# A change to a kernel

A Trainium2 kernel in raw Bass. Each change is traced through the code before it is run; then its result is given, and at the end why.

## The inputs

From the reference program:

~~~python
D_MODEL = 2048
BATCH = 1
SEQ = 512
DEPTH = 1
D_PLE = 256
RMS_EPS = 1e-6
POOL_WINDOWS = (2, 4, 8, 16)
N_POOL_GROUPS = 4
POOL_GROUP_DIM = 128
D_POOL = N_POOL_GROUPS * POOL_GROUP_DIM
N_HEADS = 12
QK_NOPE_DIM = 128
QK_ROPE_DIM = 64
QK_HEAD_DIM = QK_NOPE_DIM + QK_ROPE_DIM
V_HEAD_DIM = 128
Q_LORA_RANK = 512
KV_LORA_RANK = 512
D_ATTN = N_HEADS * V_HEAD_DIM
ROPE_THETA = 10000.0
Q_BLOCK = 128
D_MIX = D_POOL + D_ATTN
D_IN = D_POOL + Q_LORA_RANK + KV_LORA_RANK + QK_ROPE_DIM
PEER_HEADS = 8
PEER_N_KEYS = 128
PEER_N_EXPERTS = PEER_N_KEYS * PEER_N_KEYS
PEER_TOPK = 16
PEER_HALF_DIM = 128
PEER_QUERY_DIM = 2 * PEER_HALF_DIM
PEER_TOKEN_CHUNK = 128
PEER_V_SCALE = 0.5
kernel_name = "hymba_pool_mla_peer_block"
_drawn_inputs = setup_inputs
def setup_inputs(seed: int = 0) -> dict:
    key = jax.random.key(seed)
    ks = jax.random.split(key, 24)
    f32 = jnp.float32
    nrm = lambda k, shape, sc: jax.random.normal(k, shape, f32) * sc
    gain = lambda k, shape: 1.0 + 0.02 * jax.random.normal(k, shape, f32)
    L = DEPTH
    return {
        "x": jax.random.normal(ks[0], (BATCH, SEQ, D_MODEL), f32),
        "p": jax.random.normal(ks[1], (DEPTH, BATCH, SEQ, D_PLE), f32),
        "positions": jnp.broadcast_to(jnp.arange(SEQ, dtype=jnp.int32), (BATCH, SEQ)),
        "mix_norm_g": gain(ks[2], (L, D_MODEL)),
        "w_in": nrm(ks[3], (L, D_MODEL, D_IN), D_MODEL ** -0.5),
        "pool_w": nrm(ks[4], (L, N_POOL_GROUPS, POOL_GROUP_DIM, POOL_GROUP_DIM), POOL_GROUP_DIM ** -0.5),
        "pool_scale": gain(ks[5], (L, D_POOL)),
        "q_norm_g": gain(ks[6], (L, Q_LORA_RANK)),
        "w_uq": nrm(ks[7], (L, Q_LORA_RANK, N_HEADS * QK_HEAD_DIM), Q_LORA_RANK ** -0.5),
        "kv_norm_g": gain(ks[8], (L, KV_LORA_RANK)),
        "w_ukv": nrm(ks[9], (L, KV_LORA_RANK, N_HEADS * (QK_NOPE_DIM + V_HEAD_DIM)), KV_LORA_RANK ** -0.5),
        "w_o": nrm(ks[10], (L, D_MIX, D_MODEL), D_MIX ** -0.5),
        "ffn_norm_g": gain(ks[11], (L, D_MODEL)),
        "peer_wq": nrm(ks[12], (L, D_MODEL, PEER_HEADS * PEER_QUERY_DIM), D_MODEL ** -0.5),
        "peer_sub_keys": nrm(ks[13], (L, PEER_HEADS, 2, PEER_N_KEYS, PEER_HALF_DIM), PEER_HALF_DIM ** -0.5),
        "peer_u": nrm(ks[14], (L, PEER_N_EXPERTS, D_MODEL), D_MODEL ** -0.5),
        "peer_v": nrm(ks[15], (L, PEER_N_EXPERTS, D_MODEL), PEER_V_SCALE),
        "ple_norm_g": gain(ks[16], (L, D_MODEL)),
        "ple_w_gate": nrm(ks[17], (L, D_MODEL, D_MODEL), D_MODEL ** -0.5),
        "ple_w_proj": nrm(ks[18], (L, D_PLE, D_MODEL), D_PLE ** -0.5),
        "final_norm_g": gain(ks[19], (D_MODEL,)),
    }
def setup_inputs(seed=0):
    import zlib
    import numpy as np
    out = dict(_drawn_inputs(seed))
    spreads = {}
    factors = {'pool_scale': 18.488,
     'q_norm_g': 5.738,
     'kv_norm_g': 4.477,
     'ple_norm_g': 64.0,
     'final_norm_g': 8.472,
     'ffn_norm_g': 5.907}
    for name, (base, spread) in spreads.items():
        noise = np.random.default_rng([zlib.crc32(name.encode()), seed]).standard_normal(out[name].shape)
        drawn = base * np.exp(spread * noise) if base else spread * noise
        out[name] = __import__('jax').numpy.asarray(drawn.astype(out[name].dtype))
    for name, factor in factors.items():
        out[name] = (out[name] * factor).astype(out[name].dtype)
    return out
~~~

## The kernel

This version passes the check below. Parts that the changes do not touch are left out, as marked.

~~~python
from contextlib import ExitStack
import concourse.bass as bass
import numpy as np
from concourse import mybir
F32 = mybir.dt.float32
F32R = mybir.dt.float32r
BF16 = mybir.dt.bfloat16
U32 = mybir.dt.uint32
I32 = mybir.dt.int32
ALU = mybir.AluOpType
ACT = mybir.ActivationFunctionType
AX = mybir.AxisListType
P = 128
T = 512
D = 2048
DC = D // P
TC = T // P
EPS = 1e-6
HEADS = 12
LC = 512 // P
# ... lines 21 to 27 left out
TD = 352
TCD = TD // P + 1
TK = 32
# ... lines 31 to 55 left out
C_GAIN = 512
G_MIX, G_FFN, G_PLE, G_FIN, G_Q, G_KV, G_POOL = (C_GAIN + o for o in (0, 16, 32, 48, 64, 68, 72))
N_GAIN = 76
# ... lines 59 to 71 left out
def build_block(nc, x_t, p_t, positions, gains, consts, rope_cols, pool_inv, w_in, pool_w, w_head, w_v,
                w_o, w_q, keys, u_t, u_rows, v, w_proj, w_gate, out_t):
    ctx = ExitStack()
    with ctx:
# ... lines 76 to 78 left out
        def at(name, offset, shape, dtype=F32):
            return nc.alloc_sbuf_tensor_at(name, shape, dtype, offset=base + offset)
        K = 1024
# ... lines 82 to 84 left out
        h_at, one, two, rest = 40 * K, 72 * K, 136 * K, 200 * K
# ... lines 86 to 93 left out
        ident = at("ident", rest, [P, P])
        iota = at("iota", rest + 512, [P, P])
        ones = at("ones", rest + K, [P, P])
        ident_b = at("ident_b", rest + K + 512, [P, P], BF16)
        mask_b = at("mask_b", rest + K + 768, [P, P], BF16)
        gain = at("gain", rest + 2 * K, [P, N_GAIN])
# ... lines 100 to 104 left out
        rinv = at("rinv", rest + 3 * K, [P, T])
        table = at("table", rest + 5 * K, [P, T])
        acc = table
        x_rows = at("x_rows", rest + 7 * K, [P, D])
# ... lines 109 to 114 left out
        rinv_col = at("rinv_col", rest + 17 * K + 512, [P, 4])
# ... lines 116 to 183 left out
        x_rows_b = at("x_rows_b", one + 32 * K - 256, [P, D])
        row_acc_b = x_rows_b
        stage_b = [at("stage_b0", rest + 5 * K, [P, 4, P]), at("stage_b1", one + 60 * K, [P, 4, P])]
        raw_b = [at(f"raw_b{s}", one + (56 + 4 * s) * K - 256, [P, 8, P]) for s in range(2)]
        row = [at(f"row{i}", o, [P, D]) for i, o in enumerate((8 * K, 24 * K, one + 40 * K - 256, one + 48 * K - 256))]
        pt = at("pt", one + 40 * K - 256, [P, 2, T])
        pt_hi = at("pt_hi", one + 44 * K - 256, [P, 2, T], F32R)
# ... lines 191 to 196 stand in the diff
        bank = [ctx.enter_context(nc.psum_tensor(f"bank{i}", [P, T], F32)) for i in range(8)]
        def sem(name):
            return ctx.enter_context(nc.semaphore(name))
        raw_loaded = [sem(f"raw_loaded{s}") for s in range(2)]
# ... lines 201 to 215 left out
        stat_sum, stat_var, stat_std, stat_inv = (sem(f"stat_{n}") for n in ("sum", "var", "std", "inv"))
# ... lines 217 to 248 left out
        acc_step = sem("acc_step")
# ... lines 250 to 282 left out
        dots_gelu, mix_ready = sem("dots_gelu"), sem("mix_ready")
        acc_turned, acc_added = sem("acc_turned"), sem("acc_added")
        p_in = sem("p_in")
        p_hi, p_ready = sem("p_hi"), sem("p_ready")
        x3_hi_ready, x3_ready, h3_sq = (sem(f"x3_{n}") for n in ("hi", "ready", "sq"))
# ... lines 288 to 293 stand in the diff
        ROPE_STEPS = 11
        ACC = DC + 1
        def a_slot(m, par):
            return m if m or not par else GROUP
        def head_block(j):
            return j if j < HEAD_HALF else j - HEAD_HALF + 8
        def chunk(tensor, n):
            if isinstance(n, int):
                return tensor[:, n, :]
            return tensor[:, bass.ds(n, 1), :].rearrange("p a t -> p (a t)")
# ... lines 304 to 321 left out
        def place(u, slot, rows=False):
            if slot == 0 and (U_SPARE <= u < U_HOME if isinstance(u, int) else rows):
# ... lines 324 to 329 left out
        def _(sp):
            def load_unit(u, halves, parts=(0, 1)):
                for s in parts:
                    if not isinstance(u, int) or u > 0:
# ... lines 334 to 350 left out
            sp.dma_start(gain[:, :], gains).then_inc(small_in, 16)
# ... lines 352 to 355 left out
            sp.dma_start(ident[:, :], consts[:, C_IDENT:C_IDENT + P]).then_inc(const_in, 16)
# ... lines 357 to 362 left out
            sp.dma_start(pos_i[:, :], positions.to_broadcast([P, T])).then_inc(const_in, 16)
# ... lines 364 to 440 left out
            peer_group(N_GROUPS - 2, 0)
            sp.wait_ge(row_done, 2 * ALL_ROWS)
            sp.dma_start(pt[:, :, :], p_t).then_inc(p_in, 16)
            peer_group(N_GROUPS - 1, 1, last=True)
            for n in range(2):
# ... lines 446 to 453 stand in the diff
        def _(pe):
            def passes(out, blk, slot, m_hi, m_lo, first, last):
                pe.matmul(out, w_hi[slot][:, blk, :], m_hi, start=first, stop=False)
                pe.matmul(out, w_hi[slot][:, blk, :], m_lo, start=False, stop=False)
# ... lines 458 to 460 left out
            def unit(u, slot, out, x_hi, x_lo, before=None, quarter_done=None):
                for b in range(16):
# ... lines 463 to 466 left out
                    mm = passes(out, b, slot, x_hi(b), x_lo(b), b == 0, b == 15)
                    if b == 15:
                        mm.then_inc(weights_used, 1)
# ... lines 470 to 475 left out
            def unit_x1(u, slot, k, **more):
                unit(u, slot, bank[k][:, :], all_x1(x1_hi), all_x1(x1_lo), **more)
            def unit_x2(u, slot, k, **more):
                unit(u, slot, bank[k][:, :], all_x1(x2_hi), all_x1(x2_lo), **more)
            def unit_dense(u, slot, k, **more):
                unit(u, place(u, slot, rows=True), bank[k][:, 0:TD], dense_x2(x2_hi), dense_x2(x2_lo), **more)
            def in_unit(u, slot):
                if not isinstance(u, int) or u >= 6:
# ... lines 484 to 487 left out
            def x_sum(quarter):
                if quarter == 1:
                    pe.wait_ge(x_added, 2)
                    pe.matmul(bank[7][:, :], ones[:, :], x_acc[0][:, :], start=True, stop=False)
                    pe.matmul(bank[7][:, :], ones[:, :], x_acc[1][:, :], start=False, stop=True).then_inc(stat_sum, 1)
# ... lines 493 to 498 left out
            def latent_sum(i):
                pe.wait_ge(lat_sq, i + 1)
                pe.wait_ge(stat_var, i + 1)
                for c in range(LC):
                    mm = pe.matmul(bank[7][:, :], ones[:, :], sq_l[:, c, :], start=(c == 0), stop=(c == LC - 1))
                mm.then_inc(stat_sum, 1)
# ... lines 505 to 514 left out
            def project(part, u, slot, out, lat):
                for c in range(LC):
# ... lines 517 to 519 left out
                    mm = passes(out[:, :], blk, slot, l_hi[lat][:, c, :], l_lo[lat][:, c, :], c == 0, c == LC - 1)
                mm.then_inc((q_done, r_done, weights_used)[part], 1)
# ... lines 522 to 532 left out
            def turn_probs(hd, t):
# ... lines 534 to 539 left out
                for c in range(t + 1):
                    mm = pe.transpose(out[:, c * P:(c + 1) * P], prob[:, t * (t + 1) // 2 + c, :], ident[:, :])
                mm.then_inc(turned, 1)
            def mix_head(hd, par):
# ... lines 544 to 546 left out
                for c in range(TC):
                    mm = pe.matmul(bank[6][:, c * P:T], v_h[par][:, c, :], prob_t[:, c, c * P:T],
                                   start=(c == 0), stop=(c == TC - 1))
                mm.then_inc(mixed, 1)
# ... lines 551 to 571 left out
            def values(n):
                slot = (U_V + n) % 2
                for t in range(TC):
# ... lines 575 to 580 left out
                    for c in range(LC):
# ... lines 582 to 587 left out
                        mm = pe.matmul(out, l_lo[1][:, c, ts], hi_c, start=False, stop=(c == LC - 1))
                    mm.then_inc(v_made if t < TC - 1 else weights_used, 1)
# ... lines 590 to 620 left out
            def key_scores(n, k):
                pe.wait_ge(q_ready, n + 1)
                for t in range(TC):
                    mm = pe.matmul(bank[2 + k][:, t * P:(t + 1) * P], q_f[k][:, t * P:(t + 1) * P],
                                   chunk(k_all, n), start=True, stop=True)
                mm.then_inc(s_done, 1)
            pe.wait_ge(x2_ready, DC)
            unit_x2(U_WQ, U_WQ % 2, 0)
            pe.wait_ge(acc_step, ACC)
            pe.matmul(bank[7][:, :], ones[:, :], acc[:, :], start=True, stop=True).then_inc(stat_sum, 1)
# ... lines 631 to 633 left out
            def spill(n, k, u, slot, quarter_done=None):
                if not isinstance(n, int) or n >= 2:
                    pe.wait_ge(spill_out, n - 1)
                unit_dense(u, slot, 4 + k, quarter_done=quarter_done)
            def query_head(hd):
                for k in range(2):
# ... lines 640 to 642 left out
                    if not isinstance(n, int) or n > 2:
# ... lines 644 to 651 left out
            def sparse_rows(i):
                if i >= 2:
                    pe.wait_ge(rows_out, i - 1)
                for n in (2 * i, 2 * i + 1):
                    pe.wait_ge(stage_ready, n + 1)
                    for j in range(2):
                        k = 2 * (n - 2 * i) + j
                        mm = pe.transpose(bank[6 + i % 2][:, k * P:(k + 1) * P], stage[n % 2][:, j, :], ident[:, :])
                    mm.then_inc(stage_used, 1)
            def sparse_rows_b(i):
# ... lines 662 to 666 left out
                for j in range(4):
                    mm = pe.transpose(bank[6 + i % 2][:, j * P:(j + 1) * P], stage_b[i % 2][:, j, :], ident[:, :])
                mm.then_inc(stage_b_used, 1)
# ... lines 670 to 678 left out
            pe.matmul(bank[2][:, 0:2], rinv[:, T - P:T], ident[:, 0:2], start=True, stop=True)
            pe.wait_ge(stage_ready, 9)
            pe.matmul(bank[2][:, 2:4], stage[0][:, 0, :], ident[:, 0:2], start=True, stop=True).then_inc(col_made, 1)
# ... lines 682 to 686 left out
            for i in range(3):
                for t in range(1, TCD):
                    mm = pe.transpose(bank[i][:, t * P:(t + 1) * P],
                                      sel[i][:, t, :, :].rearrange("p h k -> p (h k)"), ident[:, :])
                mm.then_inc(hk_turned, 1)
            for e in range(6, PLAIN):
                alone(e)
            def g_group(q, s, first=False):
                pe.wait_ge(oh_g, q + 1)
                for half in range(2):
# ... lines 697 to 699 left out
                    for t in range(4):
                        o = 4 * half + t
                        for part in range(3):
                            mm = pe.matmul(out[:, t * P:(t + 1) * P],
# ... lines 704 to 706 left out
                    mm.then_inc(g_done, 1)
# ... lines 708 to 720 left out
            def turn_acc(i):
                if i >= 2:
                    pe.wait_ge(acc_added, i - 1)
                for j in range(4):
                    c = 4 * i + j
                    mm = pe.transpose(bank[6 + i % 2][:, j * P:(j + 1) * P], row_acc[:, c * P:(c + 1) * P], ident[:, :])
                mm.then_inc(acc_turned, 1)
            def fold_acc_b():
                pe.wait_ge(acc_added, 3)
                for c in range(DC):
                    mm = pe.matmul(bank[6][:, c * TK:(c + 1) * TK], row_acc_b[:, c * P:(c + 1) * P], fold[:, :],
                                   start=True, stop=True)
                mm.then_inc(acc_turned, 1)
# ... lines 734 to 742 left out
            def second_product(g, par, q, u, slot, first=False):
# ... lines 744 to 747 left out
                for c in range(4):
                    if not (first and q == 0):
                        pe.wait_ge(v_added, 16 * g + 4 * q - 3 + c)
                    for m in range(GROUP):
                        a = a_slot(m, par)
                        mm = passes(bank[2 + c][:, 0:TD], 4 * m + c, slot, a_hi[a][:, :], a_lo[a][:, :],
                                    m == 0, m == GROUP - 1)
                    mm.then_inc(v_done if c < 3 else weights_used, 1)
# ... lines 756 to 780 left out
            for n in range(DC):
# ... lines 782 to 788 left out
                for c in range(2):
                    mm = passes(bank[n % 4][:, :], b + c, u % 2, pt_hi[:, c, :], pt_lo[:, c, :], c == 0, c == 1)
                mm.then_inc(weights_used if n % 8 == 7 else proj_done, 1)
# ... lines 792 to 794 left out
            unit_x2(U_GATE, U_GATE % 2, 0)
            pe.wait_ge(acc_step, 2 * ACC)
            pe.matmul(bank[7][:, :], ones[:, :], acc[:, :], start=True, stop=True).then_inc(stat_sum, 1)
            unit_x2(U_GATE + 1, (U_GATE + 1) % 2, 1)
            with pe.Fori(1, DC // 2) as i:
# ... lines 800 to 807 stand in the diff
                slot = place(u, slot)
                for s in halves:
                    act.wait_ge(raw_loaded[s], 16 * u + (16 - 16 * ahead))
                    if s == 0 and not (isinstance(u, int) and u < 2):
                        act.wait_ge(weights_used, u - 1)
                    act.activation(w_hi[slot][:, 8 * s:8 * s + n, :], raw[s][:, 0:n, :], ACT.Copy)\
                       .then_inc(hi_ready, 1)
            def hi_peer(g, k, par, halves=(0, 1), first=False):
# ... lines 816 to 819 left out
                if isinstance(u, int) and U_HOME <= u < U_HOME + 2:
                    act.wait_ge(row_done, 2 * ALL_ROWS)
                x = ahead_buffer(k, par)
                for s in halves:
# ... lines 824 to 826 left out
                    act.activation(w_hi[slot][:, 8 * s:8 * s + 8, :], raw_two[x][s][:, :, :], ACT.Copy).then_inc(hi_ready, 1)
            def alone():
                act.wait_ge(small_in, 16)
            def std(k, buf):
                act.wait_ge(stat_var, k + 1)
                act.activation(buf[:, :], buf[:, :], ACT.Sqrt).then_inc(stat_std, 1)
            act.wait_ge(small_in, 16)
            for i in range(4):
# ... lines 835 to 837 left out
                for c in range(4 * i, 4 * i + 4):
                    act.activation(x1_hi[:, c, :], h[:, c, :], ACT.Copy, scale=gain[:, c:c + 1])\
                       .then_inc(x1_hi_ready, 1)
            hi(1, 1)
            for c in range(DC):
                if c == 12:
                    hi(2, 0)
                act.activation(sq_x[:, c, :], h[:, c, :], ACT.Square).then_inc(sq_ready, 1)
            hi(3, 1)
            std(0, rinv)
# ... lines 848 to 851 left out
            def latent_sq(i):
                act.wait_ge(in_out, 4 * i + 4)
                act.activation(sq_l[:, :, :], z[:, 4 * i:4 * i + 4, :], ACT.Square).then_inc(lat_sq, 1)
            def latent_hi(i):
                for c in range(LC):
                    act.wait_ge(lat_norm, 4 * i + c + 1)
                    act.activation(l_hi[i][:, c, :], z[:, 4 * i + c, :], ACT.Copy).then_inc(lat_hi, 1)
            hi(6, 0)
            latent_sq(0)
            std(1, rinv_l)
# ... lines 862 to 867 left out
            std(2, rinv_l)
# ... lines 869 to 871 left out
            act.activation(key_r[:, :], bank[6][:, :], ACT.Copy).then_inc(key_ready, 1)
            hi(U_HEAD0, U_HEAD0 % 2, n=HEAD_HALF)
            def head_q(hd):
                act.wait_ge(q_done, hd + 1)
                act.activation(q_n[:, :], bank[0][:, :], ACT.Copy, scale=SCALE).then_inc(act_proj, 1)
            def head_k(u):
                act.wait_ge(weights_used, u + 1)
                act.activation(k_n[:, :], bank[0][:, :], ACT.Copy).then_inc(act_proj, 1)
            def head_turned(hd, t):
                act.wait_ge(turned, 4 * hd + t + 1)
                act.activation(prob_t[:, 0:t + 1, t * P:(t + 1) * P],
                               bank[7][:, 0:(t + 1) * P].rearrange("p (c q) -> p c q", q=P), ACT.Copy)\
                   .then_inc(act_turned, 1)
            def head_mixed(hd, y):
                alone()
                act.wait_ge(mixed, hd + 1)
                act.activation(y, bank[6][:, :], ACT.Copy).then_inc(y_hi, 1)
# ... lines 889 to 895 left out
            def head(hd, slot, n=HEAD_HALF):
# ... lines 897 to 903 left out
                head_mixed(hd - 1, chunk(x1_hi, hd + 3))
# ... lines 905 to 909 left out
            for g in range(4):
                act.wait_ge(pool_mixed, g + 1)
                act.activation(x1_hi[:, g, :], bank[6 + g % 2][:, :], ACT.Copy,
                               scale=gain[:, G_POOL - C_GAIN + g:G_POOL - C_GAIN + g + 1]).then_inc(pool_hi, 1)
# ... lines 914 to 922 left out
            def residual_out(n, k):
# ... lines 924 to 926 left out
                act.activation(chunk(x2_hi, n), chunk(h, n), ACT.Copy,
                               scale=gain[:, bass.ds(n + G_FFN - C_GAIN, 1)])\
                   .then_inc(x2_hi_ready, 1)
                if not isinstance(n, int):
                    alone()
                    act.wait_ge(acc_step, n)
                act.activation(bank[2 + k][:, :], chunk(h, n), ACT.Square).then_inc(h_sq, 1)
# ... lines 934 to 938 left out
            def score_out(n, k):
                act.wait_ge(s_done, n + 1)
                act.activation(s_f[k][:, :, :].rearrange("p t n -> p (t n)"), bank[2 + k][:, :], ACT.Copy)\
# ... lines 942 to 945 left out
            def spill(n, k, u):
                if not isinstance(n, int) or n >= 1:
# ... lines 948 to 950 left out
                act.activation(h_out[:, :], bank[4 + k][:, 0:TD], ACT.Copy).then_inc(spill_out, 1)
# ... lines 952 to 954 left out
            std(3, rinv)
# ... lines 956 to 972 left out
            def rows_stage(n):
                if n >= 2:
                    act.wait_ge(stage_used, n - 1)
                for j in range(2):
                    c = 2 * n + j
                    ins = act.activation(stage[n % 2][:, j, :], h[:, c, T - P:T], ACT.Copy,
                                         scale=gain[:, c + G_FFN - C_GAIN:c + G_FFN - C_GAIN + 1])
                ins.then_inc(stage_ready, 1)
            def rows_evict(i):
                act.wait_ge(stage_used, 2 * i + 2)
                act.activation(x_rows[:, 4 * P * i:4 * P * (i + 1)], bank[6 + i % 2][:, :], ACT.Copy).then_inc(rows_out, 1)
            act.wait_ge(zeros_stored, 16 * 2 * PUT_TB)
            for e in range(PLAIN):
# ... lines 986 to 989 left out
                if e == 2:
                    act.wait_ge(col_made, 1)
                    act.activation(rinv_col[:, :], bank[2][:, 0:4], ACT.Copy).then_inc(col_made, 1)
# ... lines 993 to 1000 left out
                if e == 1:
                    act.activation(stage[0][:, 0, :].rearrange("p (q t) -> p q t", t=TK),
                                   rinv[:, TD:TD + TK].unsqueeze(1).to_broadcast([P, 4, TK]), ACT.Copy).then_inc(stage_ready, 1)
                if e == 5:
                    def spread(i):
                        return bank[i][:, P:TD].rearrange("p (q t) -> p q t", t=OH).unsqueeze(3)\
                            .to_broadcast([P, N_OH, OH, RUN])
                    act.wait_ge(hk_turned, 3)
                    act.activation(hk_gate[:, :], bank[2][:, P:TD], ACT.Copy).then_inc(hk_ready, 1)
                    act.activation(hk_g[:, :, 0:OH, :], spread(2), ACT.Copy).then_inc(hk_ready, 1)
                    act.activation(iota_b[:, :, :].rearrange("p a r -> p (a r)"), iota[:, :], ACT.Copy).then_inc(hk_ready, 1)
                    for i in range(2):
                        act.activation(hk_ij[:, :, OH * i:OH * (i + 1), :], spread(i), ACT.Copy).then_inc(hk_ready, 1)
# ... lines 1014 to 1021 left out
            def rows_stage_b(i):
                if i >= 2:
                    act.wait_ge(stage_b_used, i - 1)
                for j in range(4):
                    c = 4 * i + j
                    ins = act.activation(stage_b[i % 2][:, j, :].rearrange("p (q t) -> p q t", t=TK),
                                         h[:, c, TD:TD + TK].unsqueeze(1).to_broadcast([P, 4, TK]), ACT.Copy,
                                         scale=gain[:, c + G_FFN - C_GAIN:c + G_FFN - C_GAIN + 1])
                ins.then_inc(stage_b_ready, 1)
            def g_evict(b, s, q):
                for half in range(2):
                    act.wait_ge(g_done, 2 * ((TB // OH) * b + q) + half + 1)
                    t0 = OH * q + 4 * half
                    act.activation(g_blk[s][:, :, t0:t0 + 4].rearrange("p i t -> p t i"),
                                   bank[6 + half][:, :].rearrange("p (t i) -> p t i", i=NK), ACT.Copy)\
# ... lines 1037 to 1074 left out
            def rows_evict_b(i):
# ... lines 1076 to 1079 left out
                act.activation(x_rows_b[:, 4 * P * i:4 * P * (i + 1)], bank[6 + i % 2][:, :], ACT.Copy).then_inc(rows_out, 1)
# ... lines 1081 to 1083 left out
            def gated_hi(j, a):
                act.wait_ge(e_gated, j + 1)
                act.activation(a_hi[a][:, :], h_a[:, :], ACT.Copy).then_inc(e_hi, 1)
# ... lines 1087 to 1089 left out
            def third_hi(c):
                act.wait_ge(v_added, 16 * (N_GROUPS - 1) + c + 1)
                act.wait_ge(acc_added, 5)
                act.activation(x2_hi[:, c, :], h[:, c, :], ACT.Copy,
                               scale=gain[:, G_PLE - C_GAIN + c:G_PLE - C_GAIN + c + 1]).then_inc(x3_hi_ready, 1)
                if c >= 2:
                    act.wait_ge(acc_step, ACC + c)
                act.activation(sq_h[c % 2][:, :], h[:, c, :], ACT.Square).then_inc(h3_sq, 1)
# ... lines 1098 to 1148 left out
            act.activation(mix[:, :], dots[:, :], ACT.Gelu_apprx_tanh, scale=rinv_col[:, 0:1]).then_inc(dots_gelu, 1)
            act.activation(mix_b[:, :], dots_b[:, :], ACT.Gelu_apprx_tanh, scale=rinv_col[:, 2:3]).then_inc(dots_gelu, 1)
# ... lines 1151 to 1155 left out
            for c in range(2):
                act.activation(pt_hi[:, c, :], pt[:, c, :], ACT.Copy).then_inc(p_hi, 1)
            peer_group(N_GROUPS - 1, 1, last=True)
            hi(U_PROJ + 1, (U_PROJ + 1) % 2, ahead=N_AHEAD)
            for n in range(0, DC, 2):
# ... lines 1161 to 1163 left out
                act.activation(proj[:, n, :], bank[n % 4][:, :], ACT.Copy).then_inc(act_proj_out, 1)
            hi(U_GATE + 1, (U_GATE + 1) % 2, ahead=N_AHEAD)
            std(4, rinv)
            def gate_out(n, k, more=True):
                if more:
                    hi(n + U_GATE + 1, (U_GATE + 1 + k) % 2, ahead=N_AHEAD)
                act.wait_ge(gate_pre, n + 1)
# ... lines 1171 to 1177 stand in the diff
            act.activation(bank[2][:, :], h[:, 0, :], ACT.Square).then_inc(end_sq, 1)
# ... lines 1179 to 1186 stand in the diff
                slot = place(u, slot)
                for s in halves:
                    dve.wait_ge(hi_ready, 2 * u + s + 1)
                    dve.tensor_tensor(w_lo[slot][:, 8 * s:8 * s + n, :], raw[s][:, 0:n, :],
                                      w_hi[slot][:, 8 * s:8 * s + n, :].bitcast(F32), ALU.subtract)\
# ... lines 1192 to 1202 left out
            def inverse(k, buf, n):
                dve.wait_ge(stat_sum, k + 1)
                dve.tensor_scalar(buf[:, :], bank[7][:, :], 1.0 / n, EPS, ALU.mult, ALU.add).then_inc(stat_var, 1)
                dve.wait_ge(stat_std, k + 1)
                dve.reciprocal(buf[:, :], buf[:, :]).then_inc(stat_inv, 1)
                dve.wait_ge(stat_inv, k + 1)
            dve.memset(ones[:, :], 1.0).then_inc(consts_done, 1)
            for c in range(DC):
# ... lines 1211 to 1213 left out
                dve.scalar_tensor_tensor(x1_lo[:, c, :], h[:, c, :], gain[:, c:c + 1],
                                         x1_hi[:, c, :].bitcast(F32), ALU.mult, ALU.subtract).then_inc(x1_ready, 1)
            lo(1, 1)
            dve.wait_ge(const_in, 16 * 8)
            dve.tensor_copy(ident_b[:, :], ident[:, :]).then_inc(consts_done, 1)
            dve.tensor_copy(mask_b[:, :], mask_f[:, :]).then_inc(consts_done, 1)
            dve.tensor_copy(ident_r[:, :], ident[:, :]).then_inc(consts_done, 1)
            dve.tensor_reduce(fold[:, :], ident[:, :].rearrange("p (q t) -> p t q", t=TK), AX.X, ALU.add)\
               .then_inc(fold_made, 1)
            def add_squares(i):
                dve.wait_ge(sq_ready, 8 * i + 8)
                dve.tensor_reduce(x_acc[i][:, :], sq_x[:, 8 * i:8 * i + 8, :].rearrange("p c t -> p t c"), AX.X, ALU.add)\
                   .then_inc(x_added, 1)
            def in_evict(u, slot):
                dve.wait_ge(weights_used, u + 1)
                dve.tensor_tensor(chunk(z, u), bank[slot][:, :], rinv[:, :], ALU.mult).then_inc(in_out, 1)
# ... lines 1230 to 1233 left out
            inverse(0, rinv, D)
# ... lines 1235 to 1249 left out
            rope_do(dve.tensor_scalar(ang[:, :], ang[:, :], rope_c[:, 0:1], None, ALU.mult))
            rope_do(dve.tensor_scalar(turn[:, :], ang[:, :], 1 / two_pi, magic, ALU.mult, ALU.add))
            rope_do(dve.tensor_scalar(turn[:, :], turn[:, :], -magic, None, ALU.add))
            for c in (c1, c2, c3):
                rope_do(dve.scalar_tensor_tensor(ang[:, :], turn[:, :], -c, ang[:, :], ALU.mult, ALU.add))
            rope_do(dve.tensor_scalar(ang[:, :], ang[:, :], rope_c[:, 1:2], None, ALU.add))
            rope_do(dve.tensor_scalar(turn[:, :], ang[:, :], float(np.float32(np.pi)), -two_pi, ALU.is_gt, ALU.mult))
            rope_do(dve.tensor_tensor(ang[:, :], ang[:, :], turn[:, :], ALU.add))
# ... lines 1258 to 1261 left out
            def latent(i):
                inverse(i + 1, rinv_l, LC * P)
                for c in range(LC):
                    zc = z[:, 4 * i + c, :]
                    dve.scalar_tensor_tensor(zc, zc, gain[:, G_Q - C_GAIN + 4 * i + c:G_Q - C_GAIN + 4 * i + c + 1],
                                             rinv_l[:, :], ALU.mult, ALU.mult).then_inc(lat_norm, 1)
# ... lines 1268 to 1282 left out
            dve.tensor_tensor(key_p[:, :], z[:, 8, :], table[:, :], ALU.mult).then_inc(key_turned, 1)
# ... lines 1284 to 1290 left out
            def head_rv(hd):
                dve.wait_ge(r_done, hd + 1)
                dve.scalar_tensor_tensor(q_r[:, :], bank[1][:, :], SCALE, table[:, :], ALU.mult, ALU.mult)\
# ... lines 1294 to 1306 left out
            def head_mixed(hd, n):
                dve.wait_ge(y_hi, hd + 1)
                dve.tensor_tensor(chunk(x1_lo, n), bank[6][:, :], chunk(x1_hi, n).bitcast(F32), ALU.subtract)\
                   .then_inc(y_ready, 1)
            def head_softmax(hd):
# ... lines 1312 to 1316 left out
                dve.reciprocal(row_inv[:, :], row_sum[:, :]).then_inc(sum_inv, 1)
                dve.wait_ge(sum_inv, hd + 1)
                for t in range(TC):
                    a = t * (t + 1) // 2
                    pt_ = prob[:, a:a + t + 1, :]
                    dve.tensor_scalar(pt_, pt_, row_inv[:, t:t + 1], None, ALU.mult).then_inc(prob_ready, 1)
# ... lines 1323 to 1327 left out
            for g in range(4):
                dve.wait_ge(pool_hi, g + 1)
                dve.scalar_tensor_tensor(x1_lo[:, g, :], bank[6 + g % 2][:, :],
                                         gain[:, G_POOL - C_GAIN + g:G_POOL - C_GAIN + g + 1],
                                         x1_hi[:, g, :].bitcast(F32), ALU.mult, ALU.subtract).then_inc(y_ready, 1)
# ... lines 1333 to 1349 left out
            def acc_clear():
                dve.memset(acc[:, :], 0.0).then_inc(acc_step, 1)
            def acc_add(a, n, b, squares):
                dve.wait_ge(squares, n + 1)
                dve.wait_ge(acc_step, ACC * a + n + 1)
                dve.tensor_tensor(acc[:, :], acc[:, :], bank[b][:, :], ALU.add).then_inc(acc_step, 1)
            acc_clear()
            dve.wait_ge(x_again, 64)
            with dve.Fori(0, DC // 2) as i:
                for k in range(2):
# ... lines 1360 to 1362 left out
                    dve.tensor_tensor(chunk(h, n), bank[k][:, :], chunk(h, n), ALU.add).then_inc(h_ready, 1)
# ... lines 1364 to 1382 left out
            def query_out(n, k, u):
                dve.wait_ge(weights_used, u + 1)
                dve.tensor_tensor(q_f[k][:, :], bank[k][:, :], rinv[:, :], ALU.mult).then_inc(q_ready, 1)
# ... lines 1386 to 1491 left out
            def row_mix(k, b, loads, before, part_b=False):
# ... lines 1493 to 1499 left out
                dve.scalar_tensor_tensor(to[:, :], row[b][:, :], column(mix_b if part_b else mix, k), to[:, :],
                                         ALU.mult, ALU.add).then_inc(row_done, 1)
# ... lines 1502 to 1504 left out
            def split_gates():
# ... lines 1506 to 1509 left out
                for part in range(2):
                    dve.tensor_tensor(gates_left, gates_left, first_of(part), ALU.subtract).then_inc(hk_split, 1)
                    dve.wait_ge(hk_split, 2 * part + 1)
                    dve.tensor_copy(hk_g[:, :, OH * (part + 1):OH * (part + 2), :],
                                    gates_left.unsqueeze(3).to_broadcast([P, N_OH, OH, RUN])).then_inc(hk_split, 1)
# ... lines 1515 to 1519 left out
            def one_hots(q, s):
# ... lines 1521 to 1524 left out
                dve.tensor_tensor(one_ij[s][:, :, :, :], iota_b[:, None, :, :].to_broadcast(both),
                                  hk_ij[:, q, :, :].unsqueeze(2).to_broadcast(both), ALU.is_equal).then_inc(oh_ij, 1)
# ... lines 1527 to 1547 left out
            def scale(j, m, par, n, u=None, b=None):
# ... lines 1549 to 1554 left out
                dve.tensor_tensor(h_s[:, :], scores[:, 0:TD], rinv[:, 0:TD], ALU.mult).then_inc(e_scaled, 1)
# ... lines 1556 to 1566 left out
            def add_acc(i):
                dve.wait_ge(acc_turned, i + 1)
                hc = h[:, 4 * i:4 * i + 4, T - P:T]
                dve.tensor_tensor(hc, bank[6 + i % 2][:, :].rearrange("p (c k) -> p c k", k=P), hc, ALU.add)\
                   .then_inc(acc_added, 1)
            def add_acc_b():
                dve.wait_ge(acc_turned, 5)
                hc = h[:, :, TD:TD + TK]
                dve.tensor_tensor(hc, bank[6][:, :].rearrange("p (c k) -> p c k", k=TK), hc, ALU.add).then_inc(acc_added, 1)
            def peer_group(g, g2, par, first=False, last=False, rows=lambda n: None, turn=False):
                p = g * GROUP + 1
                more = g < 2 if isinstance(g, int) else False
# ... lines 1579 to 1585 left out
                def chain(j, m, m_par, n, k, row, u=None, b=None):
                    scale(j, m, m_par, n, u, b)
# ... lines 1588 to 1592 left out
                if first:
# ... lines 1594 to 1596 left out
                    scale(0, 0, par, g2, U_PEER, 0)
# ... lines 1598 to 1602 left out
                    scale(p, 3, par, g2)
                    gate(p, 3, par, g2)
                    gated_lo(p, 3, par)
                    scale(p + 1, 1, par, g2, peer_unit(g, 0), (1 + par) % 2)
# ... lines 1607 to 1617 left out
                if last:
                    scale(p + 2, 2, par, g2, peer_unit(g, 1), (2 + par) % 2)
# ... lines 1620 to 1627 left out
                def add_v(q, c):
# ... lines 1629 to 1633 left out
                    dve.tensor_tensor(hc, bank[2 + c][:, 0:TD], hc, ALU.add).then_inc(v_added, 1)
                for q in range(4):
                    k = 4 + q - (1 if last else 0)
                    chained = q == 0 and not last
                    if chained:
                        scale(p + 3, 0, 1 - par, g2 + par, peer_unit(g, 2), (3 + par) % 2)
                        rows(5)
                    elif more:
# ... lines 1642 to 1652 left out
                    elif more:
# ... lines 1654 to 1663 left out
            def third_lo(c):
                dve.wait_ge(x3_hi_ready, c + 1)
                dve.scalar_tensor_tensor(x2_lo[:, c, :], h[:, c, :],
                                         gain[:, G_PLE - C_GAIN + c:G_PLE - C_GAIN + c + 1],
                                         x2_hi[:, c, :].bitcast(F32), ALU.mult, ALU.subtract).then_inc(x3_ready, 1)
# ... lines 1669 to 1705 left out
            def first_mixes():
                mixes = mixes_of(G_DOT // 2, 0)
                def row_n(n):
                    if n == 0:
                        dve.wait_ge(dots_gelu, 2)
                        dve.tensor_tensor(mix_b[:, :], mix_b[:, :], gate_rows_b[:, :], ALU.mult)
                        dve.tensor_tensor(mix[:, :], mix[:, :], gate_rows[:, :], ALU.mult).then_inc(mix_ready, 1)
# ... lines 1713 to 1728 left out
            for n in range(1, DC, 2):
# ... lines 1730 to 1735 left out
                dve.tensor_copy(proj[:, n, :], bank[n % 4][:, :]).then_inc(dve_proj_out, 1)
            lo(U_GATE + 1, (U_GATE + 1) % 2)
            inverse(4, rinv, D)
            acc_clear()
            def gate_out(n, k, more=True):
                if more:
                    lo(n + U_GATE + 1, (U_GATE + 1 + k) % 2)
                dve.wait_ge(weights_used, n + U_GATE + 1)
                dve.tensor_tensor(g_pre[:, :], bank[k][:, :], rinv[:, :], ALU.mult).then_inc(gate_pre, 1)
                dve.wait_ge(gate_sig, n + 1)
# ... lines 1746 to 1761 stand in the diff
            pool.memset(zeros[:, :], 0.0).then_inc(zeros_made, 1)
            steps = [0]
            def win_do(ins):
                steps[0] += 1
                ins.then_inc(win_step, 1)
                pool.wait_ge(win_step, steps[0])
            for g, w in enumerate(WINDOWS):
# ... lines 1769 to 1772 left out
                for e in range(g + 1):
                    s = 2 ** e
                    win_do(pool.tensor_tensor(win[i][:, s:T], src[:, s:T], src[:, 0:T - s], ALU.add))
                    win_do(pool.tensor_copy(win[i][:, 0:s], src[:, 0:s]))
                    src, i = win[i][:, :], 1 - i
                win_do(pool.tensor_scalar(win[i][:, w:T], src[:, w:T], 1.0 / w, None, ALU.mult))
                win_do(pool.tensor_tensor(win[i][:, 0:w], src[:, 0:w], p_inv[:, g, 0:w], ALU.mult))
                pool.tensor_tensor(z[:, 9 + g, :], win[i][:, :], z[:, 9 + g, :], ALU.subtract).then_inc(pooled, 1)
            def copy_v(hd, k):
                pool.tensor_copy(v_h[k][:, :, :].rearrange("p c d -> p (c d)"), chunk(v_all, hd + 4))\
# ... lines 1783 to 1790 left out
            def put_gate_of(hd, k):
# ... lines 1792 to 1795 left out
                pool.indirect_dma_start(g_dram.rearrange("b j i t -> (b j i t)").unsqueeze(1),
                                        bass.IndirectOffsetOnAxis(ap=cell[:, hd, k:k + 1], axis=0),
                                        put_gate[:, hd, k:k + 1], None, compute_op=ALU.add)\
# ... lines 1799 to 1841 left out
            for g in range(G_DOT):
                load_group(g, EARLY + 8 * g, 4 * g if g < 2 else 4 + 2 * g, u_rows, start=0 if g else 2)
            for g in range(G_DOT, N_GROUPS - 2):
                load_group(g, 8 * (g - G_DOT), 2 * (g - G_DOT), v)
            for c in range(DC):
# ... lines 1847 to 1852 stand in the diff
    return np.asarray(g).reshape(-1, P).T
def _constants():
    c = np.zeros((P, 4 * P), np.float32)
    r = np.arange(P)
    c[:, C_IDENT:C_IDENT + P] = np.eye(P)
# ... lines 1858 to 1868 left out
def kernel(x, p, positions, mix_norm_g, w_in, pool_w, pool_scale, q_norm_g, w_uq, kv_norm_g, w_ukv, w_o,
# ... lines 1870 to 1908 left out
    return got.results[0]["out_t"].transpose(2, 1, 0).reshape(1, T, D)
~~~

## The check

Each version is built for the chip and then run in the instruction-level simulator with its race detector on. The run must end, and the outputs must be finite and agree with the reference within bounds. A version can fail by a data race, a semaphore race, a deadlock, NaN or inf, wrong values, a read of memory that it has not written, or a refusal by the build. The simulator fills memory that was never written with NaN and refuses most reads of bytes that still belong to an earlier tile. The race detector takes semaphore waits and drains, with what follows from them, as order. Queue order serves between TensorE's matmuls and transposes, except in the row-tile case below; on another engine it does not order a compute instruction's write after an earlier compute instruction's read, whatever the distance. It also counts as data races, when nothing orders them, two engines on one PSUM bank and 32-partition quadrant, reads included; two matmuls from different row tiles of one tiling mode into one bank and quadrant; and two Pool instructions in which different Q7 cores both read or both write the same 16 partitions, the cores being counted from each operand's start partition. A wait on an engine's compute instruction covers its earlier compute instructions. Most reads of SBUF or PSUM bytes last written under another tensor's name are refused, padding included.

## Change 1, to the kernel above

~~~diff
--- before.py
+++ after.py
@@ -191,6 +191,9 @@
         pt_lo = at("pt_lo", one + 48 * K - 256, [P, 2, T], F32R)
         sq_h = [at(f"sq_h{i}", one + (52 + 2 * i) * K - 256, [P, T]) for i in range(2)]
         proj = at("proj", one, [P, DC, T])
+        fin_diag = at("fin_diag", one + 32 * K, [P, 4, P])
+        fin_sq = at("fin_sq", one + 34 * K, [P, T])
+        fin_rinv = at("fin_rinv", one + 36 * K, [P, T])
         g_pre = at("g_pre", one + 56 * K, [P, T])
         g_sig = at("g_sig", one + 58 * K, [P, T])
         g_mul = at("g_mul", one + 60 * K, [P, T])
@@ -288,6 +291,9 @@
         proj_done, act_proj_out, dve_proj_out = sem("proj_done"), sem("act_proj_out"), sem("dve_proj_out")
         gate_pre, gate_sig, gate_mul, h_end = (sem(f"gate_{n}") for n in ("pre", "sig", "mul", "end"))
         end_sq = sem("end_sq")
+        fin_summed, fin_var, fin_std, fin_inv, fin_diag_ready, fin_spread = (
+            sem(f"fin_{n}") for n in ("summed", "var", "std", "inv", "diag_ready", "spread"))
+        fin_scaled, fin_copied, fin_pool = sem("fin_scaled"), sem("fin_copied"), sem("fin_pool")
         fin_ready = sem("fin_ready")
         out_stored = sem("out_stored")
         PER_TOPK = 22
@@ -446,8 +452,11 @@
                 load_unit(U_PROJ + n, packed(w_proj, n))
             with sp.Fori(0, DC) as n:
                 load_unit(n + U_GATE, packed(w_gate, n))
-            for i in range(DC // 2):
-                sp.wait_ge(fin_ready, 2 * i + 2)
+            for i in (2, 3, 0, 4, 5, 6, 1, 7):
+                if i < 2:
+                    sp.wait_ge(fin_pool, 2 * i + 2)
+                else:
+                    sp.wait_ge(fin_ready, 2 * i - 2)
                 sp.dma_start(out_t[:, 2 * i:2 * i + 2, :], proj[:, 2 * i:2 * i + 2, :]).then_inc(out_stored, 16)
             sp.wait_ge(out_stored, 16 * (DC // 2))
         @block.tensor
@@ -800,8 +809,18 @@
                 for k in range(2):
                     pe.wait_ge(gate_pre, 2 * i + k - 1)
                     unit_x2(2 * i + k + U_GATE, (U_GATE + k) % 2, k)
-            pe.wait_ge(acc_step, 3 * ACC)
-            pe.matmul(bank[7][:, :], ones[:, :], acc[:, :], start=True, stop=True).then_inc(stat_sum, 1)
+            pe.wait_ge(acc_step, 3 * ACC - 1)
+            pe.wait_ge(end_sq, DC)
+            for t in range(4):
+                pe.matmul(bank[7][:, 2 * t:2 * t + 2], acc[:, t * P:(t + 1) * P], ones[:, 0:2], start=True, stop=False)
+                mm = pe.matmul(bank[7][:, 2 * t:2 * t + 2], fin_sq[:, t * P:(t + 1) * P], ones[:, 0:2],
+                               start=False, stop=True)
+            mm.then_inc(fin_summed, 1)
+            pe.wait_ge(fin_diag_ready, 1)
+            for out in (bank[6], bank[5]):
+                for t in range(4):
+                    mm = pe.matmul(out[:, t * P:(t + 1) * P], ones[:, :], fin_diag[:, t, :], start=True, stop=True)
+                mm.then_inc(fin_spread, 1)
         @block.scalar
         def _(act):
             def hi(u, slot, halves=(0, 1), n=8, ahead=0):
@@ -1171,7 +1190,7 @@
                 act.activation(g_sig[:, :], g_pre[:, :], ACT.Sigmoid).then_inc(gate_sig, 1)
                 alone()
                 act.wait_ge(h_end, n + 1)
-                act.activation(bank[2 + k][:, :], chunk(h, n), ACT.Square).then_inc(end_sq, 1)
+                act.activation(bank[2 + k][:, :] if more else fin_sq[:, :], chunk(h, n), ACT.Square).then_inc(end_sq, 1)
             act.wait_ge(gate_pre, 1)
             act.activation(g_sig[:, :], g_pre[:, :], ACT.Sigmoid).then_inc(gate_sig, 1)
             act.wait_ge(h_end, 1)
@@ -1179,8 +1198,14 @@
             with act.Fori(0, (DC - 2) // 2) as i:
                 gate_out(2 * i + 1, 1)
                 gate_out(2 * i + 2, 0)
+            for c in range(4):
+                act.activation(proj[:, c, :], h[:, c, :], ACT.Copy,
+                               scale=gain[:, G_FIN - C_GAIN + c:G_FIN - C_GAIN + c + 1]).then_inc(fin_scaled, 1)
             gate_out(DC - 1, 1, more=False)
-            std(5, rinv)
+            act.wait_ge(fin_var, 1)
+            act.activation(rinv_col[:, :], rinv_col[:, :], ACT.Sqrt).then_inc(fin_std, 1)
+            act.wait_ge(fin_spread, 2)
+            act.activation(fin_rinv[:, :], bank[5][:, :], ACT.Copy).then_inc(fin_copied, 1)
         @block.vector
         def _(dve):
             def lo(u, slot, halves=(0, 1), n=8):
@@ -1746,16 +1771,25 @@
                 dve.tensor_tensor(g_mul[:, :], g_sig[:, :], chunk(proj, n), ALU.mult).then_inc(gate_mul, 1)
                 dve.wait_ge(gate_mul, n + 1)
                 dve.tensor_tensor(chunk(h, n), chunk(h, n), g_mul[:, :], ALU.add).then_inc(h_end, 1)
-                acc_add(2, n, 2 + k, end_sq)
+                if not isinstance(n, int) or n < DC - 1:
+                    acc_add(2, n, 2 + k, end_sq)
             gate_out(0, 0, more=False)
             with dve.Fori(0, (DC - 2) // 2) as i:
                 gate_out(2 * i + 1, 1)
                 gate_out(2 * i + 2, 0)
             gate_out(DC - 1, 1, more=False)
-            inverse(5, rinv, D)
-            for c in range(DC):
+            dve.wait_ge(fin_summed, 1)
+            dve.tensor_scalar(rinv_col[:, :], bank[7][:, 0:8].rearrange("p (t a) -> p t a", a=2)[:, :, 0],
+                              1.0 / D, EPS, ALU.mult, ALU.add).then_inc(fin_var, 1)
+            dve.wait_ge(fin_std, 1)
+            dve.reciprocal(rinv_col[:, :], rinv_col[:, :]).then_inc(fin_inv, 1)
+            dve.wait_ge(fin_inv, 1)
+            dve.tensor_tensor(fin_diag[:, :, :], ident[:, None, :].to_broadcast([P, 4, P]),
+                              rinv_col[:, :].unsqueeze(2).to_broadcast([P, 4, P]), ALU.mult).then_inc(fin_diag_ready, 1)
+            dve.wait_ge(fin_spread, 1)
+            for c in range(4, DC):
                 dve.scalar_tensor_tensor(proj[:, c, :], h[:, c, :],
-                                         gain[:, G_FIN - C_GAIN + c:G_FIN - C_GAIN + c + 1], rinv[:, :],
+                                         gain[:, G_FIN - C_GAIN + c:G_FIN - C_GAIN + c + 1], bank[6][:, :],
                                          ALU.mult, ALU.mult).then_inc(fin_ready, 1)
         @block.gpsimd
         def _(pool):
@@ -1847,6 +1881,10 @@
                 pool.wait_ge(h3_sq, c + 1)
                 pool.wait_ge(acc_step, ACC + c + 1)
                 pool.tensor_tensor(acc[:, :], acc[:, :], sq_h[c % 2][:, :], ALU.add).then_inc(acc_step, 1)
+            pool.wait_ge(fin_scaled, 4)
+            pool.wait_ge(fin_copied, 1)
+            for c in range(4):
+                pool.tensor_tensor(proj[:, c, :], proj[:, c, :], fin_rinv[:, :], ALU.mult).then_inc(fin_pool, 1)
 def _units(w, rows, cols):
     return np.ascontiguousarray(w.reshape(rows, P, cols, P).transpose(2, 1, 0, 3))
 def _columns(g):
~~~

### Trace

1. The hunks, in order.
- H1: new SBUF `fin_diag` [P,4,P] at one+32K, `fin_sq` [P,T] at one+34K, `fin_rinv` [P,T] at one+36K, 2 KiB each.
- H2: nine new `fin_*` semaphores.
- H3 (SP): stores of `proj` reordered to pairs 2,3,0,4,5,6,1,7, waiting on `fin_pool` or `fin_ready`.
- H4 (PE): column sums of `acc` and `fin_sq` into `bank[7][:, 0:8]`; `ones` × `fin_diag` into `bank[6]` and `bank[5]`; waits on `acc_step`, `end_sq`, `fin_diag_ready`.
- H5 (ACT): the last square goes to `fin_sq` instead of `bank[3]`.
- H6 (ACT): four scaled copies `h[:, c, :]` → `proj[:, c, :]`, c=0..3; Sqrt on `rinv_col`; copy `bank[5]` → `fin_rinv`; `std(5, rinv)` removed.
- H7 (DVE): `acc_add` dropped for n=15; `inverse(5, ...)` replaced; `fin_diag` built; scaling of c=4..15 reads `bank[6]`.
- H8 (Pool): `proj[:, 0:4, :]` times `fin_rinv`.

2. Placement. `proj` is 16·512·4 = 32 KiB, one..one+32K, so `fin_diag` starts at its end. The three tensors fill one+32K..one+38K, inside `x_rows_b`/`row_acc_b` (one+32K−256..one+40K−256) and below `pt` at one+40K−256. Does a late reader of `row_acc_b` race the new writes? Its printed reader is `fold_acc_b` on PE, which increments `acc_turned` (fifth count); DVE's `add_acc_b` waits `acc_turned >= 5`, and ACT's `third_hi` waits `acc_added >= 5`. Both writers, ACT and DVE, are behind the fold. Other tensors placed there stand in lines left out. Each new name is fully written before its read: `fin_sq` by the n=15 Square, `fin_diag` by the DVE product, `fin_rinv` by the copy.

3. `acc_step` count. ACC = 17. Round 2: `acc_clear` takes 34 to 35; `acc_add(2, n)` waits 34+n+1 and raises by one. n=0 waits 35 → 36; n=7 waits 42 → 43. Inside `Fori` n is not an int, so n=1..14 all add; n=14 waits 49 → 50. n=15 is an int and not below 15: skipped. The total is 50 = 3·17−1, matching `pe.wait_ge(acc_step, 3 * ACC - 1)`. `end_sq` reaches 16 with the n=15 Square, matching `pe.wait_ge(end_sq, DC)`. No wait asks for more than is given.

4. `bank[7]` sums. t=0 writes columns 0:2, t=3 columns 6:8; lhsT is [128,128], rhs `ones[:, 0:2]`, so partition p receives the sum for token t·128+p. The Trainium skill, "PSUM — Partial Sum Buffer", states that a first matmul clears the written-bits of the bank but not the data, and warns against two groups open together. Here each group is start then stop before the next begins, and matmuls complete in program order, so earlier columns keep their sums. The prior reader of `bank[7]` is DVE's `inverse(4)`; DVE's later `acc_step` increment to 50 covers it. DVE reads after `fin_summed >= 1`.

5. `rinv_col` chain. DVE write → `fin_var` → ACT Sqrt → `fin_std` → reciprocal → `fin_inv` → `fin_diag`. Earlier readers are the two Gelu activations on ACT, followed by `dve.wait_ge(dots_gelu, 2)`. The view picks columns 0,2,4,6, shape [P,4]. The DVE has one PSUM input. Closed by those waits.

6. Spread. out[m, n] = Σ_k `fin_diag`[k,t,n] = `rinv_col`[n,t], the inverse norm of token t·128+n on every partition, which is what `rinv` held. `fin_spread` is 1 after `bank[6]`, 2 after `bank[5]`. DVE reads bank 6 while PE writes bank 5 and ACT later reads bank 5: different banks. Earlier readers of bank 6 (among them `add_acc_b`, `g_evict`) and bank 5 (among them `add_v`) precede DVE's `fin_diag_ready` increment or ACT's `end_sq` 16, both awaited by PE.

7. The new ACT copies, read side. ACT reads `h[:, c, :]`, c=0..3, last written by DVE with `h_end` c+1. ACT's loop ends with `gate_out(14, 0)`, which waits `h_end >= 15`. Closed.

8. The same copies, write side. Earlier accesses to `proj[:, c, :]`: DVE reads `chunk(proj, n)` in the `g_mul` product, before its `h_end` increment n+1, so `h_end >= 15` covers c=0..3. DVE's copies to odd chunks are earlier on DVE and covered likewise. ACT itself wrote chunks 0 and 2 (`act_proj_out`). Is that same-engine write-after-write ordered? ACT later issued Sigmoid n with `gate_sig`; DVE waits `gate_sig >= n+1` before raising `h_end`; a wait on a compute instruction covers the engine's earlier compute instructions; ACT waits on `h_end`. The chain closes it.

9. Neighbours on ACT. After the copies comes `gate_out(15, 1, more=False)`: wait `gate_pre >= 16`, Sigmoid into `g_sig`, wait `h_end >= 16`, Square into `fin_sq`. The copies touch neither buffer and wait on nothing new, so no cycle forms. `bank[3]` is no longer written for n=15 and no longer read.

10. DVE final scaling, c=4..15. It writes `proj[:, c, :]`, which DVE read earlier for `g_mul`; `dve.wait_ge(gate_mul, n + 1)` orders each. It reads `h[:, 15, :]`, written by DVE with `h_end` 16. The removed `acc_add(2, 15)` took `end_sq >= 16` and `acc_step >= 50` with it. Is the read still ordered? `h_end` 16 → ACT Square → `end_sq` 16 → PE → `fin_summed` → DVE wait. It is. Operands: two SBUF inputs counting the scalar pointer, one PSUM tensor, all from partition 0.

11. Removed blocks. `inverse(5)` and `std(5)` drop waits on `stat_sum`, `stat_var`, `stat_std`, `stat_inv` at 6 together with their increments; both ends go. Nothing writes `rinv` after round 4 now.

12. Pool. It waits `fin_scaled >= 4` and `fin_copied >= 1`; all operands are SBUF from partition 0, so each Q7 core keeps its own 16 partitions in all four instructions. They write disjoint chunks and only read `fin_rinv`. The value is (h·gain)·rinv, as on DVE.

13. Stores. `fin_ready` counts c−3, total 12. i=2 covers chunks 4,5 and waits 2; i=4 chunks 8,9 waits 6; i=7 chunks 14,15 waits 12. i=0 waits `fin_pool >= 2`, i=1 waits 4. Each semaphore has one incrementing engine. Eight stores give 128 = 16·8.

14. Semaphore supply. Nine are added. The Trainium skill, "Trainium Architecture — The Big Picture", gives 256 per core; most declarations are left out, so the total cannot be formed.

15. Weighing. Counts agree, PSUM groups do not interleave, no bank is shared unordered, and values follow the same formula. The riskiest new access is ACT's early overwrite of `proj[:, 0:4, :]`, closed by `act.wait_ge(h_end, n + 1)` at n=14. The open points are the semaphore total and unseen tenants of one+32K..38K. The forecast is a pass.

Verdict before the run: it passes the check (chance of passing: 80 in 100).

### Result

The version passed the check. It also gave the right result on a Trainium2 chip.

## Why change 1 passed

A near version failed with a data race:

~~~text
PsumBankConflict: PSUM bank conflict (core 0): Activation READ(bank6) and the earlier DVE READ(bank6) both use PSUM bank 6, partitions 0-31, and nothing orders them: the earlier instruction is DVE instruction #3169 and engine Activation is only synchronized with DVE instructions through #3157.
[cut]
~~~

From that version to this one:

~~~diff
--- before.py
+++ after.py
@@ -818,7 +818,8 @@
             mm.then_inc(fin_summed, 1)
             pe.wait_ge(fin_diag_ready, 1)
-            for t in range(4):
-                mm = pe.matmul(bank[6][:, t * P:(t + 1) * P], ones[:, :], fin_diag[:, t, :], start=True, stop=True)
-            mm.then_inc(fin_spread, 1)
+            for out in (bank[6], bank[5]):
+                for t in range(4):
+                    mm = pe.matmul(out[:, t * P:(t + 1) * P], ones[:, :], fin_diag[:, t, :], start=True, stop=True)
+                mm.then_inc(fin_spread, 1)
         @block.scalar
         def _(act):
@@ -1204,6 +1205,6 @@
             act.wait_ge(fin_var, 1)
             act.activation(rinv_col[:, :], rinv_col[:, :], ACT.Sqrt).then_inc(fin_std, 1)
-            act.wait_ge(fin_spread, 1)
-            act.activation(fin_rinv[:, :], bank[6][:, :], ACT.Copy).then_inc(fin_copied, 1)
+            act.wait_ge(fin_spread, 2)
+            act.activation(fin_rinv[:, :], bank[5][:, :], ACT.Copy).then_inc(fin_copied, 1)
         @block.vector
         def _(dve):
~~~

The final inverse norm has two consumers on different engines. DVE's twelve `scalar_tensor_tensor` calls (c=4..15) read `bank[6][:, :]`, and ACT copies the same values into `fin_rinv` for Pool. No wait orders these two reads. The version holds because `for out in (bank[6], bank[5])` writes the spread twice and ACT reads `bank[5][:, :]`. DVE starts at `fin_spread >= 1`, when bank 6 is complete and PE has only bank 5 left to write. `act.wait_ge(fin_spread, 2)` keeps ACT's read behind those four matmuls.

In the near version both engines waited on `fin_spread >= 1` and read `bank[6]`. The message names that pair: "Activation READ(bank6) and the earlier DVE READ(bank6)", with ACT synchronized only through DVE #3157 and the DVE read at #3169. That read is likely one of the twelve scalings. #3157 is likely the `fin_diag` product, which reaches ACT through PE and `fin_spread`.

The rule: two engines may not touch one PSUM bank and 32-partition quadrant unordered, reads included. The message applies it. The Trainium skill, "PSUM — Partial Sum Buffer", agrees: on trn2 a ScalarE read with a VectorE read raised a collision error, and colliding readers mostly got wrong data. The near version on a chip: not run. The two-bank version gave the right result there.

The trace in hindsight. Step 6 decided it: "DVE reads bank 6 while PE writes bank 5 and ACT later reads bank 5: different banks", together with `fin_spread` being 1, then 2. Step 15 ranked ACT's early overwrite of `proj[:, 0:4, :]` as riskiest, while the near version broke on the shared bank that step 6 closed in one line. The counts hold on recount: `acc_step` 50 = 3·17−1, `fin_ready` 12, stores 16·8 = 128. Steps 2 and 14 rested on left-out lines. The pass settles both: the nine new semaphores fit, and no other tenant of one+32K..one+38K clashed with the three new tensors.

To carry over. When a change gives one PSUM result to readers on two engines, list the bank and quadrant each one reads, and check that they either read different banks or quadrants or have a wait between them. A shared wait on the producing matmul does not order the two reads against each other.
